# A change to a kernel

A Trainium2 kernel in raw Bass. Each change is traced through the code before it is run; then its result is given, and at the end why.

## The inputs

From the reference program:

~~~python
D_MODEL = 1024
BATCH = 1
SEQ = 512
DEPTH = 2
GRID_W = 64
CTX_LEN = 256
FOUR_GROUPS = 4
FOUR_GC = D_MODEL // 8
FOUR_WIDTH = FOUR_GROUPS * FOUR_GC
NA_HEADS = 8
NA_HEAD_DIM = D_MODEL // 16
NA_WIDTH = NA_HEADS * NA_HEAD_DIM
NA_WIN_ROWS = 8
NA_WIN_COLS = 16
POOL_SIZES = (2, 4, 8, 16)
POOL_GC = D_MODEL // len(POOL_SIZES)
MLP_HIDDEN = 4 * D_MODEL
N_MOD = 6
RMS_EPS = 1e-6
N_EVEN = (DEPTH + 1) // 2
N_ODD = DEPTH // 2
DEPTH_2 = 1
ATTN_HEAD_DIM = 64
ATTN_Q_HEADS = 16
ATTN_KV_HEADS = 2
ATTN_GROUP = ATTN_Q_HEADS // ATTN_KV_HEADS
ATTN_WIDTH = ATTN_Q_HEADS * ATTN_HEAD_DIM
ATTN_KV_WIDTH = ATTN_KV_HEADS * ATTN_HEAD_DIM
WINDOW = 128
ATTN_BLOCK = 128
HGRN_EXPAND = 128
HGRN_HEADS = D_MODEL // HGRN_EXPAND
HGRN_K = HGRN_EXPAND
HGRN_V = D_MODEL // HGRN_HEADS
HGRN_KEY_WIDTH = HGRN_HEADS * HGRN_K
HGRN_WIDTH = HGRN_HEADS * HGRN_V
CHUNK = 64
FFN_HIDDEN = -(-(8 * D_MODEL) // (3 * 256)) * 256
EPS = 1e-6
NEG_INF = -1e30
IN_WIDTH = sum(IN_SPLITS)
def setup_inputs(seed=0):
    out = dict(first_inputs(seed))
    for name, value in second_inputs(seed + 1).items():
        if name != "x":
            out[name + "_2"] = value
    return out
def setup_inputs(seed=0):
    import zlib
    import numpy as np
    out = dict(_drawn_inputs(seed))
    spreads = {}
    factors = {'norm1_g': 5.946,
     'q_norm_g': 8.0,
     'k_norm_g': 8.0,
     'rpb': 8.0,
     'norm_mix_g_2': 4.952,
     'b_in_2': 8.0,
     'attn_sinks_2': 58.927,
     'hgrn_lb_logits_2': 8.0,
     'hgrn_norm_g_2': 8.0,
     'norm_ffn_g_2': 3.247}
    for name, (base, spread) in spreads.items():
        noise = np.random.default_rng([zlib.crc32(name.encode()), seed]).standard_normal(out[name].shape)
        drawn = base * np.exp(spread * noise) if base else spread * noise
        out[name] = __import__('jax').numpy.asarray(drawn.astype(out[name].dtype))
    for name, factor in factors.items():
        out[name] = (out[name] * factor).astype(out[name].dtype)
    return out
~~~

## The kernel

This version passes the check below. Parts that the changes do not touch are left out, as marked.

~~~python
from contextlib import ExitStack
import numpy as np
import concourse.bass as bass
from concourse import mybir
F32 = mybir.dt.float32
F32R = mybir.dt.float32r
ALU = mybir.AluOpType
ACT = mybir.ActivationFunctionType
AX_X = mybir.AxisListType.X
P = 128
D = 1024
KC = D // P
S = 512
L = 256
BC = 256
# ... lines 16 to 18 left out
KB = 1024
# ... lines 20 to 25 left out
FG = 4
RAW = 4
PLAN = [("v", 2), ("k", 2), ("q", 2), ("f", 2), ("wout", 4), ("mlp0", 32), ("pool", 4), ("mlp1", 32),
        ("aq", 4), ("akv", 1), ("ga", 8), ("hgrn", 16), ("gb", 8), ("wout2", 4), ("ffn", 34)]
FIRST, _at = {}, 0
for _name, _n in PLAN:
    FIRST[_name] = _at
    _at += _n
BLOCKS = _at
# ... lines 35 to 42 stand in the diff
C_ID, C_ONH, C_ONE, C_EPS, C_EPSQ, C_ONV, C_SEL, C_END = 0, 128, 256, 257, 258, 259, 387, 389
V_G1, V_G2, V_QG, V_KG, V_MIX, V_FFN, V_FIN, V_PS, V_HG, V_BQ, V_BK, V_BGA, V_BGB, V_BHQ, V_BHF, V_BHG, V_LB, V_SINK, V_END = (
    0, 16, 32, 33, 34, 42, 50, 58, 66, 74, 82, 83, 91, 99, 107, 115, 123, 139, 155)
HG_HEADS = 8
def build_program(nc, t):
    es = ExitStack()
    with es:
        def sem(name):
            return es.enter_context(nc.semaphore(name))
        base = 16512
        def at(name, shape, dt, offset):
            return nc.alloc_sbuf_tensor_at(name, shape, dt, offset=base + offset)
        o = 0
        h = at("h", [P, KC, S], F32, o); o += 16 * KB
        uh = at("uh", [P, KC, S], F32R, o); o += 16 * KB
        ul = at("ul", [P, KC, S], F32R, o); o += 16 * KB
# ... lines 59 to 61 left out
        raw = at("raw", [P, RAW, KC, BC], F32, o); o += 32 * KB
        wh = at("wh", [P, 2, KC, BC], F32R, o); o += 16 * KB
        wl = at("wl", [P, 2, KC, BC], F32R, o); o += 16 * KB
        A = o
        o += 92 * KB
        con = at("con", [P, C_END + 3], F32, o); o += 1568
        vec = at("vec", [P, V_END + 5], F32, o); o += 640
        bmod = at("bmod", [P, 96], F32, o); o += 384
        modc = at("modc", [P, 96], F32, o); o += 384
        mx = at("mx", [P, KC, 2, 2], F32, o); o += 128
        gm = at("gm", [P, 6, KC], F32, o); o += 192
# ... lines 73 to 76 left out
        rc = at("rc", [P, 2, 4], F32, o); o += 32
# ... lines 78 to 102 left out
        sq = at("sq", [P, 2, S], F32, A + 80 * KB)
# ... lines 104 to 110 left out
        rrow = at("rrow", [P, 2, P], F32, A + 74 * KB)
        ah = at("ah", [P, KC, S], F32R, A)
        al = at("al", [P, KC, S], F32R, A + 16 * KB)
        mh = at("mh", [P, KC, S], F32R, A + 32 * KB)
        ml = at("ml", [P, KC, S], F32R, A + 48 * KB)
        rsb = at("rsb", [P, S], F32, A + 78 * KB)
        ccol = at("ccol", [P, 2], F32, A + 77 * KB)
# ... lines 118 to 123 stand in the diff
        akT = at("akT", [P, S], F32, A + 48 * KB)
        av = at("av", [P, 4, P], F32, A + 50 * KB)
# ... lines 126 to 158 left out
        bank = [nc.alloc_psum_tensor(f"bank{i}", [P, S], F32) for i in range(8)]
        raw_full = [sem(f"raw_full{i}") for i in range(RAW)]
        split_hi, split_lo = sem("split_hi"), sem("split_lo")
        bank_full = [sem(f"bank_full{i}") for i in range(4)]
        bank_free = [sem(f"bank_free{i}") for i in range(4)]
        c_in, const_in, x_in, ctx_in = sem("c_in"), sem("const_in"), [sem(f"x_in{i}") for i in range(2)], sem("ctx_in")
        modf_in = [sem(f"modf_in{i}") for i in range(8)]
        mraw_full = [sem(f"mraw_full{i}") for i in range(2)]
        mdot_done, mcol_ready, crow_full, crow_ready = sem("mdot_done"), sem("mcol_ready"), sem("crow_full"), sem("crow_ready")
        csil_ready, csilp_zero, csilp_ready, x_added, c_added, rows_full, rows_copied, mod0_full, mod0_ready, gx_ready = (
            sem("csil_ready"), sem("csilp_zero"), sem("csilp_ready"), sem("x_added"), sem("c_added"), sem("rows_full"), sem("rows_copied"),
            sem("mod0_full"), sem("mod0_ready"), sem("gx_ready"))
        sq_summed, sq_ready, sq_added, sum_full, root_ready, rstd_ready, rms_full = (
            sem("sq_summed"), sem("sq_ready"), sem("sq_added"), sem("sum_full"), sem("root_ready"), sem("rstd_ready"), sem("rms_full"))
        t_ready, uhi_ready, ulo_ready = sem("t_ready"), sem("uhi_ready"), sem("ulo_ready")
        gain_ready = sem("gain_ready")
        xhi_ready, xlo_ready, rsb_ready, first_done = sem("xhi_ready"), sem("xlo_ready"), sem("rsb_ready"), sem("first_done")
# ... lines 176 to 195 stand in the diff
        merged_ready, ga_open = sem("merged_ready"), sem("ga_open")
        GB_GATE = (gq0, sg, gq2, gq3)
        hg_in, att_zero = sem("hg_in"), sem("att_zero")
        q_sig, f_sig, k_done, f_lin, f_log = sem("q_sig"), sem("f_sig"), sem("k_done"), sem("f_lin"), sem("f_log")
        cum_ready, diff_ready, ex_done, qd_done, kd_done, qb_done, kr_done = (
            sem("cum_ready"), sem("diff_ready"), sem("ex_done"), sem("qd_done"), sem("kd_done"), sem("qb_done"), sem("kr_done"))
        krt_full, krt_copied, att_full, att_done, upd_full, st_done, oh_full = (
            sem("krt_full"), sem("krt_copied"), sem("att_full"), sem("att_done"), sem("upd_full"), sem("st_done"), sem("oh_full"))
        osq_ready, osum_full, oroot_ready, orstd_ready, on_ready, on_gated, yh_ready = (
            sem("osq_ready"), sem("osum_full"), sem("oroot_ready"), sem("orstd_ready"), sem("on_ready"), sem("on_gated"), sem("yh_ready"))
# ... lines 206 to 216 left out
        ones_v = con[:, C_ONV:C_ONV + P]
        sel = con[:, C_SEL:C_SEL + 2]
# ... lines 219 to 223 left out
        def mod(layer, j, k):
            return modc[:, 48 * layer + 8 * j + k:48 * layer + 8 * j + k + 1]
# ... lines 226 to 229 left out
        def bank_of(b, half):
            return 2 * (b % 2) + half
        def used(b, q=0, per=0):
            return b // 2 + (per // 2) * q if per else b // 2
# ... lines 234 to 239 left out
        def wait_block(eng, b, q=0, per=0):
            eng.wait_ge(bank_full[bank_of(b, 1)], used(b, q, per) + 1)
# ... lines 242 to 263 left out
        def added(name):
            return 6 * (NORM[name] - 2 - (NORM[name] > NORM["mlp1"]))
        def norm_sqs(name):
            return sqs0 if name == "ctx" else sqs1
        def norm_banks(name):
            return bank[6], bank[7]
        def gain_x(k, e):
            return gm[:, 0:2, :].rearrange("p a k -> p (a k)")[:, 2 * k + e:2 * k + e + 1]
        def mod_summed(eng, m, q=0, per=0):
            eng.wait_ge(mdot_done, 2 * (m + 1) + 2 * per * q if per else 2 * (m + 1))
        def mod_part(m):
            if MOD_EARLY <= m < MOD_MID:
# ... lines 276 to 285 stand in the diff
            if name == "x":
                eng.wait_ge(x_in[k // 4], 16)
                return
            if name == "ctx":
                eng.wait_ge(ctx_in, 16)
                return
            if name == "mlp1":
                eng.wait_ge(yp_free, k + 1)
                return
            b = H_FROM[name] + k // 2
            eng.wait_ge(bank_free[bank_of(b, k % 2)], used(b) + 1)
# ... lines 297 to 311 left out
        def _(sp):
# ... lines 313 to 375 left out
            for n in range(16):
                if n == 4:
                    sp.wait_ge(ccol_full, 1)
# ... lines 379 to 381 left out
            with sp.Fori(2, 4) as q:
                for j in range(8):
                    load(m0 + j, (t["w1_0"] if j < 4 else t["w2_0"])[4 * q + j % 4], q, 8)
                    if j >= 2:
                        load_mod(16 + j - 2, q, 6)
# ... lines 387 to 398 stand in the diff
                load(b0 + j, t["w_att2"][j])
                if j == 3:
                    wait_block(sp, b0)
                    sp.dma_start(wmask[:], t["wmask"]).then_inc(b2_in, 16)
                    sp.dma_start(bvrow[:], t["bvrow"]).then_inc(b2_in, 16)
# ... lines 404 to 428 left out
        def _(act):
            def split(b, q=0, per=0, part=None):
                s = b % RAW
                nk = chunks_of(b, per)
                if part == 1:
                    act.activation(wh[:, b % 2, nk // 2:nk], raw[:, s, nk // 2:nk], ACT.Copy).then_inc(split_hi, 4)
                    return
                act.wait_ge(raw_full[s], 16 * (b // RAW + 1) + 16 * (per // RAW) * q if per else 16 * (b // RAW + 1))
                slot, c = place(b, per)
                if (per or b >= 2) and not c:
                    act.wait_ge(bank_full[bank_of(b, 1)], used(b, q, per))
                if 2 <= b < 4:
                    act.wait_ge(ctx_full, b - 1)
                if part == 0:
                    act.activation(wh[:, b % 2, 0:nk // 2], raw[:, s, 0:nk // 2], ACT.Copy)
                    return
                act.activation(wh[:, slot, c:c + nk], raw[:, s, 0:nk], ACT.Copy).then_inc(split_hi, 4)
            def squares(name, src, ks, n=S):
                i = NORM[name]
                for k in ks:
                    h_wait(act, name, k)
                    if k >= 2:
                        act.wait_ge(sq_added, added(name) + max(k - 2, 1))
                    elif i:
                        act.wait_ge(sum_full, i)
                    act.activation(sq[:, k % 2, 0:n], src[:, k, :], ACT.Square).then_inc(sq_ready, 1)
# ... lines 455 to 483 stand in the diff
                        ins = act.activation(hi[:, k, :], tt[:, k % 2, 0:n], ACT.Identity, bias=shift(k))
                    ins.then_inc(uhi_ready, 1)
# ... lines 486 to 488 left out
            for k in range(KC):
                h_wait(act, "x", k)
                act.activation(sqx[:, k, :], h[:, k, :], ACT.Square).then_inc(sq_ready, 1)
# ... lines 492 to 597 left out
            root("mlp0")
            def mlp(layer, after):
                b0 = FIRST[f"mlp{layer}"]
                def group(q, last=False, first=False):
                    for j in range(8):
                        for half in range(2 if j < 4 else 0):
# ... lines 604 to 610 stand in the diff
                            act.wait_ge(bank_full[bi], used(b0 + j, q, 8) + 1)
                            act.wait_ge(square_ready, SQ0 + 32 * layer + m - 1 + 8 * q)
                            act.activation(r1[:, m % 2], bank[bi][:], ACT.Relu).then_inc(bank_free[bi], 1)
# ... lines 614 to 656 stand in the diff
            b0 = FIRST["aq"]
            for j in range(5):
                for half in range(2 if j < 4 else 1):
                    bi = bank_of(b0 + j, half)
                    out, col = (aqT[:, 2 * j + half, :], V_BQ + 2 * j + half) if j < 4 else (akT[:], V_BK)
                    if j == 0:
                        act.wait_ge(bank_free[bi], used(b0) + 1)
                        act.activation(out, tt[:, half], ACT.Identity, bias=vec[:, col:col + 1]).then_inc(first_done, 1)
# ... lines 665 to 836 left out
        def _(pool):
            def split(b, q=0, per=0):
                pool.wait_ge(split_hi, lows(b, 4, q, per))
                nk = chunks_of(b, per)
                slot, c = place(b, per)
                for k in range(0, nk, 2):
                    pool.tensor_tensor(wl[:, slot, c + k:c + k + 2], raw[:, b % RAW, k:k + 2], f32(wh[:, slot, c + k:c + k + 2]), ALU.subtract).then_inc(split_lo, 8 // nk)
            def add_squares(name, ks, n=S):
                i, sqs = NORM[name], norm_sqs(name)
# ... lines 846 to 899 left out
            def mlp(layer, after):
                def group(q, last=False):
                    for j in range(8):
                        split(FIRST[f"mlp{layer}"] + j + 1, q, 8)
                        if last and j > 4:
                            add_squares(after, (2 * (j - 5), 2 * (j - 5) + 1))
                with pool.Fori(0, 3) as q:
                    group(q)
                group(3, True)
                add_squares(after, (6,))
# ... lines 910 to 934 left out
        def _(pe):
# ... lines 936 to 939 left out
            def product(b, xh, xl, q=0, per=0, nk=KC, ready=None, after=None):
# ... lines 941 to 943 left out
                for k, half in order:
# ... lines 945 to 949 left out
                    if not per and not half and k % 2 == 0:
                        pe.wait_ge(split_lo, lows(b, 4 if k + 2 == nk else k // 2 + 1))
                    w = slice(P * half, P * half + P)
                    last = passes(bank[bi][:], wh[:, b % 2, k, w], wl[:, b % 2, k, w], xh[:, k, :], xl[:, k, :], k == 0, k == nk - 1)
                    if k == nk - 1:
                        last.then_inc(bank_full[bi], 1)
# ... lines 956 to 962 stand in the diff
                    bi = bank_of(b, half)
                    if b >= 2:
                        pe.wait_ge(bank_free[bi], used(b))
                    for a in range(2):
                        tok = slice(P * (2 * half + a), P * (2 * half + a) + P)
                        for k in range(nk):
                            if half == 0 and a == 0:
                                if ready:
                                    ready(first + k)
                                if k % 2 == 0:
                                    pe.wait_ge(split_lo, lows(b, k // 2 + 1 if nk == KC else 4))
                            last = passes(bank[bi][:, BC * a:BC * a + BC], uh[:, first + k, tok], ul[:, first + k, tok], wh[:, b % 2, c + k, :], wl[:, b % 2, c + k, :], k == 0, k == nk - 1)
                    last.then_inc(bank_full[bi], 1)
# ... lines 976 to 982 left out
            def row_sum(k):
                pe.wait_ge(sq_ready, 8 * NORM["mlp1"] + k + 1)
                last = rows(norm_banks("mlp1")[0], sq[:, k % 2], k == 0, k == KC - 1)
                if k < KC - 1:
                    last.then_inc(sq_summed, 1)
                return last
# ... lines 989 to 994 stand in the diff
                    pe.wait_ge(sq_added, added(name) + 6)
# ... lines 996 to 1001 stand in the diff
                pe.wait_ge(rstd_ready, i + 1)
                for a in range(n // P):
                    if name not in ("x", "ctx"):
                        last = pe.matmul(rms[:, P * a:P * a + P], ident[:, 32 * a:32 * a + 1].to_broadcast([P, P]), rrow[:, 1, :], start=True, stop=True)
                    else:
                        last = pe.matmul(rms[:, P * a:P * a + P], rc[:, 1, a:a + 1].to_broadcast([P, P]), ident, start=True, stop=True)
                last.then_inc(rms_full, 1)
            def normalise(name, n=S):
                norm_sum(name, n)
                if name not in ("x", "ctx"):
                    keep_clock(2)
                norm_spread(name, n)
                if name not in ("x", "ctx"):
                    keep_clock(8)
            def first_product(name, b):
                def ready(k):
                    if k == 2:
# ... lines 1019 to 1025 stand in the diff
                    last = pe.matmul(bank[k // 4][:, P * (k % 4):P * (k % 4) + P], csil[:, k, 0:1].to_broadcast([P, P]), ident, start=True, stop=True)
                    if k % 4 == 3:
                        last.then_inc(crow_full, 1)
# ... lines 1029 to 1104 left out
            def beside(b):
                def after(half):
# ... lines 1107 to 1208 left out
            for i in range(len(PAIRS) + 3):
                if i < len(PAIRS):
                    scores(i)
                if i >= 3:
                    values(i - 3)
# ... lines 1214 to 1237 stand in the diff
                b0, i = FIRST[f"mlp{layer}"], NORM[f"mlp{layer}"]
# ... lines 1239 to 1262 stand in the diff
                        pe.wait_ge(bank_free[bi], used(b0 + g) + 1)
                if m >= 2:
                    pe.wait_ge(yp_free, m - 1)
                w = slice(P * (m % 2), P * (m % 2) + P)
                for i in range(4):
                    lo, hi = max(0, P * i - 8), min(S, P * i + P + 8)
                    kind = 0 if i == 0 else 2 if i == 3 else 1
                    r = lo - (P * i - 8)
# ... lines 1271 to 1279 stand in the diff
            for j in range(1, 4):
                product(b0 + j, uh, ul, ready=normed("mix2") if j == 1 else None)
# ... lines 1282 to 1437 left out
            for j in range(10):
                if j < 6:
                    product(b0 + 24 + j, uh, ul)
                else:
                    product(b0 + 24 + j, ah, al, nk=6, ready=(lambda k: pe.wait_ge(z_lo, 16 + k + 1)) if j == 6 else None)
            normalise("final")
        @block.vector
        def _(dve):
            def norm_factor(name, n=S):
# ... lines 1447 to 1454 stand in the diff
            def columns_ready(u):
                dve.wait_ge(mod0_full, u + 1)
                b = bmod[:, u:u + 9:8].rearrange("p (e a) -> p e a", a=1)
                dve.tensor_tensor(mx[:, u], bank[4 + u % 2][:, 2 * P:2 * P + 4].rearrange("p (e a) -> p e a", a=2), b.to_broadcast([P, 2, 2]), ALU.add).then_inc(mod0_ready, 1)
                dve.wait_ge(mod0_ready, u + 1)
                out = gm[:, 0:2, :].rearrange("p a k -> p (a k)")[:, 2 * u:2 * u + 2]
# ... lines 1461 to 1467 stand in the diff
                        dve.wait_ge(ulo_ready, 8 * i + k - 1)
                    dve.scalar_tensor_tensor(tt[:, k % 2, 0:n], src[:, k, :], gain(k), rms[:, 0:n], ALU.mult, ALU.mult).then_inc(t_ready, 1)
                def low(k):
                    dve.wait_ge(uhi_ready, 8 * i + k + 1)
                    if shift is None:
                        ins = dve.tensor_tensor(lo[:, k, :], tt[:, k % 2, 0:n], f32(hi[:, k, :]), ALU.subtract)
                    else:
                        ins = dve.scalar_tensor_tensor(lo[:, k, :], tt[:, k % 2, 0:n], shift(k), f32(hi[:, k, :]), ALU.add, ALU.subtract)
                    ins.then_inc(ulo_ready, 1)
                if name == "x":
                    for k in range(KC):
                        scaled(k)
                        low(k)
                        if k < KC - 1:
                            columns_ready(k + 1)
                    return
                for k in range(KC + 1):
                    if k < KC:
                        scaled(k)
                    if k == 0 and name in EARLY:
                        dve.tensor_copy(rsb[:], rms[:]).then_inc(rsb_ready, 1)
                    if k:
                        low(k - 1)
# ... lines 1491 to 1497 stand in the diff
                    bi = bank_of(b, half)
# ... lines 1499 to 1505 stand in the diff
                dve.wait_ge(gain_ready, n - 1)
            def mod_dot(m, q=0, per=0):
                part, col = mod_part(m), mdot[:, m % 2]
                dve.wait_ge(mraw_full[m % 2], 16 * (m // 2 + 1) + 8 * per * q if per else 16 * (m // 2 + 1))
                for a in range(2):
                    dve.tensor_tensor_reduce(part[:, a], part[:, a], csilb[:], 1.0, 0.0, ALU.mult, ALU.add, col[:, a:a + 1]).then_inc(mdot_done, 1)
# ... lines 1512 to 1576 left out
            def normalise(i):
                dve.wait_ge(p_exp, 2 * i + 2)
                dve.reciprocal(stat[:, 9 + 10 * (i % 2), :], stat[:, 7 + 10 * (i % 2), :]).then_inc(p_recip, 1)
                dve.wait_ge(p_recip, i + 1)
                for e in range(2):
                    x = sc[:, i % 3, e, :]
                    dve.tensor_scalar(x, x, stat[:, 9 + 10 * (i % 2), e:e + 1], None, ALU.mult).then_inc(p_norm, 1)
# ... lines 1584 to 1609 left out
            for b in range(8, 12):
                if b == 11:
                    dve.wait_ge(srow_full, 1)
                    dve.tensor_copy(srow[:], bank[4][:, 0:BC]).then_inc(srow_ready, 1)
                    dve.wait_ge(ccol_full, 1)
                    dve.tensor_copy(ccol[:], bank[4][:, BC:BC + 2]).then_inc(ccol_ready, 1)
                for half in range(2):
                    add_to_h(b, 2 * (b - 8) + half, mod(0, 2, 2 * (b - 8) + half), 0)
                    if b > 8:
                        plain_lows("mlp0", (2 * (b - 9) + half,))
# ... lines 1620 to 1632 stand in the diff
                            mod_dot(16 + j, q, 6)
                        if first and j == 4:
                            dve.wait_ge(mcol_ready, 16)
                        for half in range(2):
                            m = 2 * (j % 4) + half
# ... lines 1638 to 1682 stand in the diff
            norm("mix2", h, lambda k: vec[:, V_MIX + k:V_MIX + k + 1], None, uh, ul)
            dve.wait_ge(lb_ready, 3)
            dve.tensor_scalar(lbs[:, 1, :], lbs[:, 0, :], -1.0, 1.0, ALU.mult, ALU.add).then_inc(lb_ready, 1)
            first_scale("mix2", FIRST["aq"])
            b = FIRST["aq"] + 4
            dve.wait_ge(b2_in, 32)
            dve.wait_ge(bank_full[bank_of(b, 1)], used(b) + 1)
            dve.tensor_tensor(av[:], bank[bank_of(b, 1)][:].rearrange("p (a n) -> p a n", a=4),
                              bvrow[:].rearrange("p (a n) -> p a n", a=1).to_broadcast([P, 4, P]), ALU.add).then_inc(bank_free[bank_of(b, 1)], 1)
# ... lines 1692 to 1896 left out
                hidden(24 + j, 16 + j, j)
            for j in range(6, 10):
# ... lines 1899 to 1905 stand in the diff
    rows, cols = w.shape
    return np.ascontiguousarray(w.reshape(rows // P, P, cols // BC, BC).transpose(2, 1, 0, 3))
# ... lines 1908 to 1910 left out
def layout(i):
# ... lines 1912 to 1929 left out
    aq, akv, hq, hf, hi, hg, ga, gb = (slice(x, y) for x, y in zip((0, 1024, 1280, 2304, 3328, 4352, 5376, 6400), (1024, 1280, 2304, 3328, 4352, 5376, 6400, 7424)))
# ... lines 1931 to 1979 left out
    for g, win in enumerate((2, 4, 8, 16)):
        for n in range(S):
            lo, hi = max(0, n - win // 2), min(S, n + win - win // 2)
            full[g, lo:hi, n] = 1 / (hi - lo)
            full[g, n, n] -= 1
    band = np.zeros((P, 3, FG, 144), f)
    for kind, tile in enumerate((0, 1, 3)):
        lo, hi = max(0, P * tile - 8), min(S, P * tile + P + 8)
# ... lines 1988 to 2007 left out
~~~

## The check

Each version is built for the chip and then run in the instruction-level simulator with its race detector on. The run must end, and the outputs must be finite and agree with the reference within bounds. A version can fail by a data race, a semaphore race, a deadlock, NaN or inf, wrong values, a read of memory that it has not written, or a refusal by the build. The simulator fills memory that was never written with NaN and refuses most reads of bytes that still belong to an earlier tile.

## Change 1, to the kernel above

~~~diff
--- before.py
+++ after.py
@@ -35,8 +35,11 @@
 NORM = {"x": 0, "ctx": 1, "mlp0": 2, "pool": 3, "mlp1": 4, "mix2": 5, "ffn": 6, "final": 7}
 H_FROM = {"mlp0": FIRST["wout"], "pool": FIRST["mlp0"] + 28, "mix2": FIRST["mlp1"] + 28,
           "ffn": FIRST["wout2"], "final": FIRST["ffn"] + 30}
-EARLY = {"mlp0": 0, "mix2": 1, "ffn": 2}
-THIRD = {"mlp0": FIRST["mlp0"] + 2, "mix2": FIRST["aq"] + 2, "ffn": FIRST["ffn"] + 2}
+FULL = {"x": 0, "ctx": 1, "mlp0": 2, "mlp1": 3, "mix2": 4, "ffn": 5, "final": 6}
+PLAIN = {"mlp0": 0, "pool": 1, "mlp1": 2, "mix2": 3, "ffn": 4}
+EARLY = {"mlp0": 0, "mlp1": 1, "mix2": 2, "ffn": 3}
+COLUMNS = ("x", "ctx", "pool")
+THIRD = {"mlp0": FIRST["mlp0"] + 2, "mlp1": FIRST["mlp1"] + 2, "mix2": FIRST["aq"] + 2, "ffn": FIRST["ffn"] + 2}
 MOD0, MODS = 12, 40
 DOTS0 = ((12,), (13,), (14,), (15,), (16, 17), (18, 19), (20,), (21,))
 MOD_EARLY, MOD_MID = 6, 10
@@ -118,6 +121,7 @@
         srow = at("srow", [P, BC], F32, A + 75 * KB)
         r1 = at("r1", [P, 2, S], F32, A + 64 * KB)
         v1 = at("v1", [P, 2, S], F32, A + 68 * KB)
+        prow = at("prow", [P, FG, BC], F32, A + 88 * KB)
         band = at("band", [P, 3, FG, 144], F32, A)
         zt = at("zt", [P, FG, 4, BC], F32, A + 16 * KB)
         aqT = at("aqT", [P, KC, S], F32, A + 32 * KB)
@@ -176,20 +180,21 @@
         ccol_full, ccol_ready = sem("ccol_full"), sem("ccol_ready")
         srow_full, srow_ready = sem("srow_full"), sem("srow_ready")
         ctx_full, ctx_free = sem("ctx_full"), sem("ctx_free")
-        v_copied, vwin_in, tab_in, dft_in, w4_in = (
-            sem("v_copied"), sem("vwin_in"), sem("tab_in"), sem("dft_in"), sem("w4_in"))
-        hsq_ready, hsum_full, hroot_ready, hrstd_ready, hn_done = (
-            sem("hsq_ready"), sem("hsum_full"), sem("hroot_ready"), sem("hrstd_ready"), sem("hn_done"))
+        vwin_in, tab_in, dft_in, w4_in = (
+            sem("vwin_in"), sem("tab_in"), sem("dft_in"), sem("w4_in"))
+        hsq_ready, hsum_full, hroot_ready, hrstd_ready = (
+            sem("hsq_ready"), sem("hsum_full"), sem("hroot_ready"), sem("hrstd_ready"))
         f_folded, cw_full, cw_ready, y_full, y_ready, four_full, four_hi, four_lo = (
             sem("f_folded"), sem("cw_full"), sem("cw_ready"), sem("y_full"), sem("y_ready"),
             sem("four_full"), sem("four_hi"), sem("four_lo"))
-        tm_zero, tm_half, tm_ready, s_full, smax, p_exp, p_recip, p_norm = (
-            sem("tm_zero"), sem("tm_half"), sem("tm_ready"), sem("s_full"), sem("smax"),
+        tm_zero, tm_ready, s_full, smax, p_exp, p_recip, p_norm = (
+            sem("tm_zero"), sem("tm_ready"), sem("s_full"), sem("smax"),
             sem("p_exp"), sem("p_recip"), sem("p_norm"))
         pt_full, pt_copied, o_full, o_hi, o_lo = sem("pt_full"), sem("pt_copied"), sem("o_full"), sem("o_hi"), sem("o_lo")
         square_ready, a_hi, a_lo = sem("square_ready"), sem("a_hi"), sem("a_lo")
+        prow_full, prow_ready = sem("prow_full"), sem("prow_ready")
         band_in, yp_full, yp_free = sem("band_in"), sem("yp_full"), sem("yp_free")
-        b2_in, lb_ready, akv_ready = sem("b2_in"), sem("lb_ready"), sem("akv_ready")
+        b2_in, lb_ready = sem("b2_in"), sem("lb_ready")
         s2_full, smax2, sink_in, p2_exp, p2_recip, p2_norm = (
             sem("s2_full"), sem("smax2"), sem("sink_in"), sem("p2_exp"), sem("p2_recip"), sem("p2_norm"))
         pt2_full, pt2_copied, o2_full, o2_hi, o2_lo = sem("pt2_full"), sem("pt2_copied"), sem("o2_full"), sem("o2_hi"), sem("o2_lo")
@@ -276,10 +281,12 @@
                 return (mmid0, mmid1)[m % 2][:]
             return mraw[:, m % 2]
         def plain(name):
-            return (mh, ml) if name == "mix2" else (ah, al)
+            if name == "pool":
+                return uh, ul
+            return (mh, ml) if name in ("mlp1", "mix2") else (ah, al)
         def plain_gain(name, k):
-            if name == "mlp0":
-                return gm[:, 2, k:k + 1]
+            if name in ("mlp0", "pool", "mlp1"):
+                return gm[:, NORM[name], k:k + 1]
             c = (V_MIX if name == "mix2" else V_FFN) + k
             return vec[:, c:c + 1]
         def h_wait(eng, name, k):
@@ -387,12 +394,15 @@
             b0 = FIRST["pool"]
             for g in range(FG):
                 load(b0 + g, t["w_pool"][g], nk=2)
-                if g == 2:
-                    wait_block(sp, FIRST["pool"] - 1)
-                    sp.dma_start(band[:], t["band"]).then_inc(band_in, 16)
+            wait_block(sp, FIRST["pool"] - 1)
+            sp.dma_start(band[:], t["band"]).then_inc(band_in, 16)
             b0 = FIRST["mlp1"]
             with sp.Fori(0, 4) as q:
                 for j in range(8):
+                    if j == 0:
+                        sp.wait_ge(prow_full, 2)
+                    if j == 4:
+                        sp.wait_ge(ccol_full, 2)
                     load(b0 + j, (t["w1_1"] if j < 4 else t["w2_1"])[4 * q + j % 4], q, 8)
             b0 = FIRST["aq"]
             for j in range(5):
@@ -455,29 +465,24 @@
             def plain_highs(name, ks):
                 for k in ks:
                     h_wait(act, name, k)
-                    if name == "mlp0" and k == 0:
-                        act.wait_ge(gain_ready, 1)
+                    if name in ("mlp0", "pool", "mlp1") and k == 0:
+                        act.wait_ge(gain_ready, NORM[name] - 1)
                     act.activation(plain(name)[0][:, k, :], h[:, k, :], ACT.Identity, scale=plain_gain(name, k)).then_inc(xhi_ready, 1)
             def statistics(name, ks):
                 for k in ks:
                     squares(name, h, (k,))
-                    if name in EARLY:
+                    if name in PLAIN:
                         plain_highs(name, (k,))
             def root(name, n=S):
                 i = NORM[name]
                 act.wait_ge(sum_full, i + 1)
-                out, c = (rrow[:, 0, :], P) if name not in ("x", "ctx") else (rc[:, 0, 0:n // P], n // P)
+                out, c = (rrow[:, 0, :], P) if name not in COLUMNS else (rc[:, 0, 0:n // P], n // P)
                 act.activation(out, norm_banks(name)[0][:, 0:c], ACT.Sqrt, bias=eps_col, scale=P / D).then_inc(root_ready, 1)
-            def highs(name, shift, hi, n=S, beside=None, between=None):
-                i = NORM[name]
+            def highs(name, shift, hi, n=S):
                 for k in range(KC):
-                    if beside is not None and k in (2, 3):
-                        split(beside, part=k - 2)
-                    if between is not None and k == 6:
-                        between()
                     if name in EARLY and k in (4, 5):
                         split(THIRD[name], part=k - 4)
-                    act.wait_ge(t_ready, 8 * i + k + 1)
+                    act.wait_ge(t_ready, 8 * FULL[name] + k + 1)
                     if shift is None:
                         ins = act.activation(hi[:, k, :], tt[:, k % 2, 0:n], ACT.Copy)
                     else:
@@ -604,7 +609,7 @@
                             bi, m = bank_of(b0 + j, half), 2 * j + half
                             if first and j == 0:
                                 act.wait_ge(bank_free[bi], used(b0) + 1)
-                                act.wait_ge(ccol_ready, 1)
+                                act.wait_ge(ccol_ready, layer + 1)
                                 act.wait_ge(square_ready, SQ0 + 32 * layer + m - 1)
                                 act.activation(r1[:, m % 2], tt[:, half], ACT.Relu, bias=ccol[:, half:half + 1]).then_inc(first_done, 1)
                                 continue
@@ -614,43 +619,40 @@
                         if (not last or j < 7) and not (first and j == 0):
                             split(b0 + j + 2, q, 8)
                         if last and j >= 4:
-                            if j < 7 or after not in EARLY:
+                            if j < 7:
                                 statistics(after, (2 * (j - 4), 2 * (j - 4) + 1))
                             else:
                                 statistics(after, (6,))
                                 split(b0 + 33)
                                 statistics(after, (7,))
-                if layer == 0:
-                    group(0, first=True)
-                with act.Fori(1 - layer, 3) as q:
+                group(0, first=True)
+                with act.Fori(1, 3) as q:
                     group(q)
                 group(3, True)
-                root(after)
-                if layer == 0:
-                    split(b0 + 33)
-                    split(b0 + 34)
             highs("mlp0", lambda k: mod(0, 3, k), uh)
             mlp(0, "pool")
             b0 = FIRST["pool"]
-            def pool_out(g):
-                for half in range(2):
-                    bi = bank_of(b0 + g, half)
-                    act.wait_ge(bank_full[bi], used(b0 + g) + 1)
-                    act.activation(zt[:, g, 2 * half:2 * half + 2, :], bank[bi][:].rearrange("p (a n) -> p a n", a=2), ACT.Copy).then_inc(bank_free[bi], 1)
-                if g == 0:
-                    split(b0 + 3)
-                if g >= 2:
-                    split(b0 + g + 2)
-            highs("pool", lambda k: mod(1, 0, k), uh, between=lambda: pool_out(0))
-            for g in range(1, FG):
-                pool_out(g)
-            for k in range(KC):
-                h_wait(act, "mlp1", k)
+            def shift_row(i):
+                act.wait_ge(prow_full, i + 1)
+                act.activation(prow[:, 2 * i:2 * i + 2, :], bank[4 + i][:].rearrange("p (a n) -> p a n", a=2), ACT.Copy).then_inc(prow_ready, 1)
+            split(b0 + 2)
+            shift_row(0)
+            root("pool")
+            shift_row(1)
+            split(b0 + 3)
+            def pool_squares(k):
+                plain_highs("mlp1", (k,))
                 act.wait_ge(sum_full, NORM["mlp1"]) if k < 2 else act.wait_ge(sq_summed, k - 1)
                 act.activation(sq[:, k % 2], h[:, k, :], ACT.Square).then_inc(sq_ready, 1)
+            split(FIRST["mlp1"])
+            for k in range(KC):
+                if k == 2:
+                    split(FIRST["mlp1"] + 1)
+                pool_squares(k)
             root("mlp1")
             highs("mlp1", lambda k: mod(1, 3, k), uh)
             mlp(1, "mix2")
+            root("mix2")
             highs("mix2", None, uh)
             act.wait_ge(lb_ready, 1)
             act.activation(lbs[:, 0, :], lbs[:, 0, :], ACT.Sigmoid).then_inc(lb_ready, 1)
@@ -956,7 +958,7 @@
                         if after:
                             after(half)
             def normed(name):
-                return lambda k: pe.wait_ge(ulo_ready, 8 * NORM[name] + k + 1)
+                return lambda k: pe.wait_ge(ulo_ready, 8 * FULL[name] + k + 1)
             def product_by_token(b, first=0, nk=KC, ready=None):
                 c = place(b)[1]
                 for half in range(2):
@@ -989,6 +991,7 @@
             def norm_sum(name, n=S):
                 i, sums_ = NORM[name], norm_banks(name)[0]
                 if name == "mlp1":
+                    row_sum(KC - 3)
                     row_sum(KC - 2)
                     last = row_sum(KC - 1)
                 else:
@@ -996,6 +999,15 @@
                     rows(sums_, norm_sqs(name), True, False)
                     pe.wait_ge(sq_ready, 8 * i + 8)
                     last = rows(sums_, sq[:, 1], False, True)
+                last.then_inc(sum_full, 1)
+            def pool_sum():
+                i, sqs = NORM["pool"], norm_sqs("pool")
+                pe.wait_ge(sq_added, added("pool") + 6)
+                for a in range(S // P):
+                    pe.matmul(bank[6][:, a:a + 1], sqs[:, P * a:P * a + P], ones_v[:, 0:1], start=(a == 0), stop=False, skip_group_check=True)
+                pe.wait_ge(sq_ready, 8 * i + 8)
+                for a in range(S // P):
+                    last = pe.matmul(bank[6][:, a:a + 1], sq[:, 1, P * a:P * a + P], ones_v[:, 0:1], start=False, stop=(a == S // P - 1), skip_group_check=True)
                 last.then_inc(sum_full, 1)
             def norm_spread(name, n=S):
                 i, rms = NORM[name], norm_banks(name)[1]
@@ -1019,7 +1031,7 @@
                         norm_sum(name)
                     if k == 4:
                         norm_spread(name)
-                    pe.wait_ge(xlo_ready, 8 * EARLY[name] + k + 1)
+                    pe.wait_ge(xlo_ready, 8 * PLAIN[name] + k + 1)
                 product(b, *plain(name), ready=ready)
             def silu_rows():
                 for k in range(KC):
@@ -1214,24 +1226,24 @@
                 if 2 <= i < len(PAIRS) + 2:
                     turn(i - 2)
             pe.wait_ge(p_norm, 2 * len(PAIRS))
-            def shift_rows(b):
+            def shift_rows(b, layer):
                 pe.wait_ge(raw_full[b % RAW], 16 * (b // RAW + 1))
-                pe.wait_ge(mcol_ready, 8)
+                pe.wait_ge(mcol_ready, (8, MODS)[layer])
                 for k in range(KC):
                     g = k % 4
-                    last = pe.matmul(bank[4][32 * g:32 * g + 32, 0:BC], mod(0, 3, k).to_broadcast([P, 32]), raw[:, b % RAW, k, :], start=(k < 4), stop=(k >= 4))
+                    last = pe.matmul(bank[(4, 7)[layer]][32 * g:32 * g + 32, 0:BC], mod(layer, 3, k).to_broadcast([P, 32]), raw[:, b % RAW, k, :], start=(k < 4), stop=(k >= 4))
                 last.then_inc(srow_full, 1)
-            def shift_columns():
-                pe.wait_ge(srow_ready, 1)
+            def shift_columns(layer):
+                pe.wait_ge(srow_ready, layer + 1)
                 for half in range(2):
-                    last = pe.matmul(bank[4][:, BC + half:BC + half + 1], srow[:, P * half:P * half + P], sel[:, 0:1], start=True, stop=True)
+                    last = pe.matmul(bank[(4, 7)[layer]][:, BC + half:BC + half + 1], srow[:, P * half:P * half + P], sel[:, 0:1], start=True, stop=True)
                 last.then_inc(ccol_full, 1)
             def behind(b, half):
                 if b == 11 and half == 0:
-                    shift_columns()
+                    shift_columns(0)
             for b in range(8, 12):
                 if b == 11:
-                    shift_rows(FIRST["mlp0"])
+                    shift_rows(FIRST["mlp0"], 0)
                 product(b, uh, ul, ready=(lambda k: pe.wait_ge(o_lo, max(k - 3, 1))) if b == 8 else None,
                         after=lambda half: behind(b, half))
             def mlp(layer):
@@ -1239,24 +1251,33 @@
                 def group(q, first=False):
                     for j in range(8):
                         if first and j == 0:
-                            first_product("mlp0", b0)
+                            first_product(f"mlp{layer}", b0)
                         elif j < 4:
                             product(b0 + j, uh, ul, q, 8, ready=normed(f"mlp{layer}") if j == (1 if first else 0) else None)
                         else:
                             product(b0 + j, ah, al, q, 8,
                                     ready=(lambda k: pe.wait_ge(a_lo, SQ0 + 32 * layer + k + 1 + 8 * q)) if j == 4 else None)
-                if layer == 0:
-                    group(0, True)
-                with pe.Fori(1 - layer, 4) as q:
+                group(0, True)
+                with pe.Fori(1, 4) as q:
                     group(q)
             mlp(0)
-            normalise("pool")
             b0 = FIRST["pool"]
-            for g in range(FG):
-                product_by_token(b0 + g, first=2 * g, nk=2, ready=normed("pool"))
-            pe.wait_ge(band_in, 16)
-            for m in range(KC):
+            def pool_shift():
+                pe.wait_ge(mcol_ready, MODS)
+                for g in range(FG):
+                    pe.wait_ge(raw_full[(b0 + g) % RAW], 16 * ((b0 + g) // RAW + 1))
+                    for k in range(2):
+                        last = pe.matmul(bank[4 + g // 2][:, BC * (g % 2):BC * (g % 2) + BC], mod(1, 0, 2 * g + k).to_broadcast([P, P]), raw[:, (b0 + g) % RAW, k, :],
+                                         start=(k == 0), stop=(k == 1))
+                    if g % 2:
+                        last.then_inc(prow_full, 1)
+            def pool_product(g):
+                product_by_token(b0 + g, first=2 * g, nk=2, ready=lambda k: pe.wait_ge(xlo_ready, 8 * PLAIN["pool"] + k + 1))
+            def pool_band(m):
                 g = m // 2
+                if m == 0:
+                    pe.wait_ge(band_in, 16)
+                    pe.wait_ge(prow_ready, 2)
                 if m % 2 == 0:
                     for half in range(2):
                         bi = bank_of(b0 + g, half)
@@ -1271,9 +1292,20 @@
                     last = pe.matmul(bank[4 + m % 2][:, lo:hi], zt[:, g, i, w], band[:, kind, g, r:r + hi - lo],
                                      start=(i == 0), stop=(i == 3), skip_group_check=True)
                 last.then_inc(yp_full, 1)
-                if m >= 2:
-                    row_sum(m - 2)
-            normalise("mlp1")
+                if m >= 3:
+                    row_sum(m - 3)
+            pool_shift()
+            pool_sum()
+            for g in range(3):
+                pool_product(g)
+            pool_band(0)
+            pool_band(1)
+            pool_product(3)
+            shift_rows(FIRST["mlp1"], 1)
+            for m in range(2, KC):
+                pool_band(m)
+                if m == 5:
+                    shift_columns(1)
             mlp(1)
             b0 = FIRST["aq"]
             first_product("mix2", b0)
@@ -1447,8 +1479,8 @@
                 i, c = NORM[name], n // P
                 dve.wait_ge(root_ready, i + 1)
                 if i:
-                    dve.wait_ge(rms_full, i)
-                if name not in ("x", "ctx"):
+                    dve.wait_ge(rms_full, FULL.get(name, i))
+                if name not in COLUMNS:
                     dve.reciprocal(rrow[:, 1, :], rrow[:, 0, :]).then_inc(rstd_ready, 1)
                 else:
                     dve.reciprocal(rc[:, 1, 0:c], rc[:, 0, 0:c]).then_inc(rstd_ready, 1)
@@ -1461,7 +1493,7 @@
                 dve.scalar_tensor_tensor(out, mx[:, u, 1], 1.0, vec[:, V_G1 + u:V_G1 + u + 1].to_broadcast([P, 2]), ALU.add, ALU.mult).then_inc(gx_ready, 1)
                 dve.wait_ge(gx_ready, u + 1)
             def norm(name, src, gain, shift, hi, lo, n=S):
-                i, rms = NORM[name], norm_banks(name)[1]
+                i, rms = FULL[name], norm_banks(name)[1]
                 dve.wait_ge(rms_full, i + 1)
                 def scaled(k):
                     if k >= 2:
@@ -1491,7 +1523,7 @@
             def plain_lows(name, ks):
                 hi, lo = plain(name)
                 for k in ks:
-                    dve.wait_ge(xhi_ready, 8 * EARLY[name] + k + 1)
+                    dve.wait_ge(xhi_ready, 8 * PLAIN[name] + k + 1)
                     dve.scalar_tensor_tensor(lo[:, k, :], h[:, k, :], plain_gain(name, k), f32(hi[:, k, :]), ALU.mult, ALU.subtract).then_inc(xlo_ready, 1)
             def first_scale(name, b):
                 for half in range(2):
@@ -1499,7 +1531,7 @@
                     dve.wait_ge(bank_full[bi], used(b) + 1)
                     if half == 0:
                         dve.wait_ge(rsb_ready, EARLY[name] + 1)
-                        dve.wait_ge(ulo_ready, 8 * NORM[name] + 8)
+                        dve.wait_ge(ulo_ready, 8 * FULL[name] + 8)
                     dve.tensor_tensor(tt[:, half], bank[bi][:], rsb[:], ALU.mult).then_inc(bank_free[bi], 1)
             def gain_of(n, scale, g):
                 dve.scalar_tensor_tensor(gm[:, n, :], scale, 1.0, g, ALU.add, ALU.mult).then_inc(gain_ready, 1)
@@ -1620,13 +1652,13 @@
                 if b == 8:
                     gain_of(2, modc[:, 32:40], vec[:, V_G2:V_G2 + 8])
             plain_lows("mlp0", (6, 7))
-            def mlp(layer):
+            def mlp(layer, after):
                 b0, n0 = FIRST[f"mlp{layer}"], 32 * layer
                 def group(q, last=False, first=False):
                     for j in range(8):
                         if first and j == 0:
-                            first_scale("mlp0", b0)
-                        if first:
+                            first_scale(f"mlp{layer}", b0)
+                        if first and layer == 0:
                             for m in DOTS0[j]:
                                 mod_dot(m)
                         elif layer == 0 and j < 6:
@@ -1638,45 +1670,70 @@
                             if j >= 4:
                                 add_to_h(b0 + j, m, mod(layer, 5, m), q, 8)
                                 if last and j > 4:
-                                    plain_lows("mix2", (m - 2,))
+                                    plain_lows(after, (m - 2,))
                                 continue
                             bi = bank_of(b0 + j, half)
                             dve.wait_ge(bank_free[bi], used(b0 + j, q, 8) + 1)
                             if first and j == 0:
-                                dve.wait_ge(first_done, 2 * EARLY["mlp0"] + half + 1)
+                                dve.wait_ge(first_done, 2 * EARLY[f"mlp{layer}"] + half + 1)
                             dve.wait_ge(a_lo, SQ0 + n0 + m - 1 + 8 * q)
                             dve.tensor_tensor(v1[:, m % 2], r1[:, m % 2], r1[:, m % 2], ALU.mult).then_inc(square_ready, 1)
                             dve.wait_ge(square_ready, SQ0 + n0 + m + 1 + 8 * q)
                             dve.tensor_copy(ah[:, m], v1[:, m % 2]).then_inc(a_hi, 1)
                             dve.wait_ge(a_hi, n0 + m + 1 + 8 * q)
                             dve.tensor_tensor(al[:, m], v1[:, m % 2], f32(ah[:, m]), ALU.subtract).then_inc(a_lo, 1)
+                group(0, first=True)
+                with dve.Fori(1, 3) as q:
+                    group(q)
                 if layer == 0:
-                    group(0, first=True)
-                    with dve.Fori(1, 4) as q:
-                        group(q)
-                else:
-                    with dve.Fori(0, 3) as q:
-                        group(q)
-                    group(3, last=True)
-                    plain_lows("mix2", (6, 7))
+                    dve.wait_ge(mcol_ready, 34)
+                    gain_of(3, modc[:, 56:64], vec[:, V_G1 + 8:V_G1 + 16])
+                group(3, last=True)
+                plain_lows(after, (6, 7))
             norm_factor("mlp0")
             norm("mlp0", h, lambda k: gm[:, 2, k:k + 1], lambda k: mod(0, 3, k), uh, ul)
             dve.memset(stat[:, 4, 0:1], 0.0).then_inc(square_ready, SQ0)
             dve.memset(stat[:, 4, 1:2], 0.0).then_inc(a_lo, SQ0)
-            mlp(0)
+            mlp(0, "pool")
             dve.wait_ge(mcol_ready, MODS)
-            gain_of(3, modc[:, 56:64], vec[:, V_G1 + 8:V_G1 + 16])
             gain_of(4, modc[:, 80:88], vec[:, V_G2 + 8:V_G2 + 16])
             dve.tensor_tensor(gm[:, 5, :], modc[:, 64:72], vec[:, V_PS:V_PS + 8], ALU.mult).then_inc(gain_ready, 1)
             norm_factor("pool")
-            norm("pool", h, lambda k: gm[:, 3, k:k + 1], lambda k: mod(1, 0, k), uh, ul)
-            dve.wait_ge(gain_ready, 4)
-            for m in range(KC):
+            dve.wait_ge(rstd_ready, NORM["pool"] + 1)
+            def pool_out(g):
+                if g % 2 == 0:
+                    dve.wait_ge(prow_ready, g // 2 + 1)
+                for half in range(2):
+                    b = FIRST["pool"] + g
+                    bi = bank_of(b, half)
+                    dve.wait_ge(bank_full[bi], used(b) + 1)
+                    for a in range(2):
+                        tile = 2 * half + a
+                        last = dve.scalar_tensor_tensor(zt[:, g, tile, :], bank[bi][:, BC * a:BC * a + BC], rc[:, 1, tile:tile + 1], prow[:, g, :], ALU.mult, ALU.add)
+                    last.then_inc(bank_free[bi], 1)
+            def pooled(m):
                 dve.wait_ge(yp_full, m + 1)
                 dve.scalar_tensor_tensor(h[:, m, :], bank[4 + m % 2][:], gm[:, 5, m:m + 1], h[:, m, :], ALU.mult, ALU.add).then_inc(yp_free, 1)
+            for g in range(3):
+                pool_out(g)
+            dve.wait_ge(gain_ready, 4)
+            pooled(0)
+            pooled(1)
+            plain_lows("mlp1", (0, 1))
+            pool_out(3)
+            pooled(2)
+            dve.wait_ge(srow_full, 2)
+            dve.tensor_copy(srow[:], bank[7][:, 0:BC]).then_inc(srow_ready, 1)
+            for m in range(3, KC):
+                pooled(m)
+                plain_lows("mlp1", (m - 1,))
+                if m == 6:
+                    dve.wait_ge(ccol_full, 2)
+                    dve.tensor_copy(ccol[:], bank[7][:, BC:BC + 2]).then_inc(ccol_ready, 1)
+            plain_lows("mlp1", (KC - 1,))
             norm_factor("mlp1")
             norm("mlp1", h, lambda k: gm[:, 4, k:k + 1], lambda k: mod(1, 3, k), uh, ul)
-            mlp(1)
+            mlp(1, "mix2")
             dve.tensor_tensor(lbs[:, 0, :], vec[:, V_LB:V_LB + 8], vec[:, V_LB + 8:V_LB + 16], ALU.subtract).then_inc(lb_ready, 1)
             dve.tensor_scalar(lbs[:, 2, :], vec[:, V_BHF:V_BHF + 8], -1.0, None, ALU.mult).then_inc(lb_ready, 0 + 1)
             norm_factor("mix2")
@@ -1899,7 +1956,7 @@
                 for half in range(2):
                     add_to_h(b0 + 24 + j, 2 * (j - 6) + half, None)
             norm_factor("final")
-            dve.wait_ge(rms_full, NORM["final"] + 1)
+            dve.wait_ge(rms_full, FULL["final"] + 1)
             for k in range(KC):
                 dve.scalar_tensor_tensor(fin[:, k, :], h[:, k, :], vec[:, V_FIN + k:V_FIN + k + 1], norm_banks("final")[1][:], ALU.mult, ALU.mult).then_inc(out_ready, 1)
 def blocks(w, kc=KC):
~~~

### Trace

1. Hunks in order.
   - Tables: `FULL` indexes norms that spread rms, `PLAIN` indexes norms with early hi/lo parts, `EARLY` gains mlp1, `COLUMNS` gains pool, `THIRD` gains mlp1.
   - New `prow`, 4 KiB at A+88K. Semaphores: four dropped, `prow_full` and `prow_ready` added.
   - `plain`/`plain_gain`: pool uses uh/ul, mlp1 uses mh/ml, gains are gm[2..4].
   - SP: band load moved, waits on `prow_full` and `ccol_full` added.
   - ACT: `plain_highs`, `root` and `highs` reindexed; mlp1 gets a first group; pool stage rewritten.
   - PE: `pool_sum`, `pool_shift`, `pool_band`, and `shift_rows`/`shift_columns` on bank 7.
   - DVE: `pool_out`, `pooled`, gain 3 moved before group 3, reindexed waits.

2. Space. A spans 92 KiB and `prow` ends at 92 KiB exactly; `sq` ends at 84 KiB. Whether an omitted declaration shares 88–92 KiB is not visible. The write is late in any case: PE waits `mcol_ready, MODS` before `pool_shift`, so the modulation dots have finished. `band` is 6912 B at A, `zt` is A+16..32K, mh/ml are A+32..64K: disjoint.

3. Gain 3. `mod(1,1,*)` is modc 56:64. With two columns per dot from column 16, these are m=20..23. The wait is `mcol_ready, 34`. Group 0 does m up to 21, q=1 does 22..27, q=2 does 28..33, so 34 dots exist before group 3. Is 34 reachable without group 3? The dots are; the line incrementing `mcol_ready` is left out. Gain counts: pool waits NORM-1=2, mlp1 waits 3, and gm[5] makes 4. Consistent.

4. Pool's hi/lo parts overwrite uh/ul in the last group of mlp0. Could PE still read uh? `h_wait("pool",0)` needs bank_free of block 12+28=40, freed by DVE after bank_full of 40, which PE finishes after blocks 36..39, the last uh readers. The Trainium skill states that matmuls start and complete in program order. DVE's ul write follows `xhi_ready`, hence the same chain.

5. Splits at the mlp0/pool border. Blocks 44..47 are pool, 48..79 mlp1. ACT splits 44 at j=6, 45 between statistics 6 and 7, then 46 before `root("pool")`. Formerly 46 came after `root`; did that order Pool's split of 44 before 46's write into the same wh slot? Pool's j=7 split(44) precedes its `add_squares` of 4,5, and ACT's `squares` at k=7 waits `sq_added` at added+5. That keeps the order even if 44 were split with eight chunks. Block 47 follows, then 48 waits for 46's bank_full and 49 for 47's. The split total is unchanged: 44 to 49, each once.

6. Raw lifetime. PE now reads raw directly in `pool_shift` (slots 0..3) and `shift_rows` (block 48, slot 0). Block 48 overwrites slot 0 only after `prow_full` 2, and that semaphore rises after the last shift matmul of each pair. Block 52 overwrites slot 0 at j=4, after `ccol_full` 2; `shift_columns` follows `shift_rows` on PE. Both reads are covered, and all four pool loads precede the SP wait.

7. Pool norm arithmetic. `pool_sum` starts only at a=0 in bank 6; the Trainium skill says first_mm clears the whole bank's bits on the quadrants written, so columns 1..3 overwrite, and the second pass adds. It sums sqs for k=0..6 plus sq[:,1] for k=7. The output is token per partition, giving rc[:,1,tile], which matches zt's token partitions. `root` reads four columns, the same width rc holds. `norm_factor("pool")` waits rms_full 3: x, ctx and mlp0 have given 3. DVE waits `rstd_ready` 4 before its own read.

8. Shift row. Banks 4 and 5 hold two 256-column groups each; the second group's start clears bits, not data, and the first group is complete. ACT copies each bank to prow after `prow_full`; DVE waits `prow_ready` 1 for g=0, 2 for g=2. `pool_band(0)` waits `prow_ready` 2 before writing bank 4. `scalar_tensor_tensor` has one PSUM tensor input and SBUF others: legal.

9. Run of the pool loop.
   - PE: products 0,1,2; product 2 needs bank_free 23 from `pool_out(0)`. Bands 0,1; product 3 needs `pool_out(1)`; shift rows; bands 2..7.
   - DVE: out 0,1,2, pooled 0,1, `plain_lows` 0,1, out 3, pooled 2, srow.
   - ACT: split 48 (block 46 full), highs/squares 0,1, split 49 (block 47 full), then 2.

   Does DVE's wait for xhi of 1 hold PE? No: PE is at product 3, whose bank was freed earlier. m=3: band needs yp_free 2, and row_sum(0) needs square 0. m=5: yp_free 4 from pooled(3); DVE's lows(2) needs highs(2), which precedes square 2; square 1 needs only sum_full 4. lows(4) needs highs(4), behind square(3), which waits sq_summed 2, given by row_sum(1) in band 4. m=7: yp_free 6; lows(6) sits behind square(5), which needs row_sum(3) in band 6. Last: square(7) waits sq_summed 6, given by row_sum(5) in `norm_sum`. Rows 0..4 in bands plus 5,6,7 make eight. No cycle.

10. Bank 7. `shift_rows` starts each quadrant once (k<4) and accumulates once. DVE copies after `srow_full` 2; PE writes columns after `srow_ready` 2; DVE copies ccol after `ccol_full` 2. Could `norm_spread("mlp1")` hit bank 7 during that copy? It waits rstd_ready 5, raised by a DVE reciprocal after the copy on the FIFO queue. Closed. Bank 6: row_sum(0) needs a square issued after `root("pool")` on ACT.

11. mlp1's first block. Block 48 takes mh/ml with xlo_ready 16+k+1; PLAIN is 2. ACT's `highs` splits THIRD=50 at k=4,5, and group 0 skips j=0's split, so 50 is split once. The split waits for block 48, which needs plain parts, the norm sums and, for `norm_spread`, `rstd_ready` 5, all already supplied. `norm` then uses FULL=3: t, uhi, ulo start at 24, which x, ctx and mlp0 filled. uh/ul rewrite follows rms_full 4, behind every pool product.
   first_done: mlp1 counts 3,4 after mlp0's 1,2; rsb_ready 2; ccol_ready 2. bank_free gets one increment from `first_scale` and none from the first relu. ah/al overwrite band/zt only after DVE has seen block 48 full, later than all bands.

12. Later norms. mix2 has FULL 4, PLAIN 3, EARLY 2; ffn 5, 4, 3; final waits rms_full 7. Uses of dropped semaphores or old indices in omitted lines cannot be seen. The root for mix2 is now called after `mlp(1, ...)`; pool's is called by itself. `sum_full` still counts one per norm, pool included, so `i+1` holds.

13. Weighing. No printed line shows a cycle, race or stale read. The riskiest new access is PE's direct read of raw slot 0 for block 48, closed by `sp.wait_ge(ccol_full, 2)` at j=4; next is the reuse of uh/ul, closed by `h_wait`. What remains open is unprinted: the increments behind `mcol_ready` 34 and the neighbours of `prow`. The forecast is a pass.

Verdict before the run: it passes the check (chance of passing: 77 in 100).

### Result

The version passed the check. It also gave the right result on a Trainium2 chip.

## Why change 1 passed

A near version read memory that it had not written, or went out of bounds:

~~~text
RuntimeError: Attempt to read data for sbuf tensor mraw_82 (id: 39) accessed memory that's potentially conflicting with
  - ml_106 (line 57, 
~~~

From that version to this one:

~~~diff
--- before.py
+++ after.py
@@ -1659,5 +1659,5 @@
                         if first and j == 0:
                             first_scale(f"mlp{layer}", b0)
-                        if first:
+                        if first and layer == 0:
                             for m in DOTS0[j]:
                                 mod_dot(m)
~~~

The change makes layer 1 of the DVE code run `group(0, first=True)`, which earlier only layer 0 did. The easiest break sits inside that group: the modulation dots in `DOTS0[j]`. The line that keeps it right is `if first and layer == 0:`; `elif layer == 0 and j < 6:` already excludes layer 1.

The near version had only `if first:`. In layer 1 its first dot is m=12 at j=0. That is at or above `MOD_MID`=10, so `mod_part` returns `mraw[:, m % 2]`. The wait `mraw_full` for 16 * (m // 2 + 1) was met in layer 0 and holds nothing back. By then the bytes belong to `ml`: the change gives mlp1 `(mh, ml)`, `plain_lows("mlp1", ...)` writes it, and `first_scale` waits for the block that consumes it. The message names that pair, a read of `mraw_82` against `ml_106`; that the reader is `mod_dot` is likely, since the gate is the only line that differs. The address of `mraw` is left out, so the overlap comes from the message. The deciding rule, that bytes owned by a later tile may not be read under the old name, comes from the statement of the check and the message. What the stray dots would do on a chip is not run.

The rest holds: `raw` slot 0 is kept until `ccol_full` 2.

The trace in hindsight. No single step decided the forecast; steps 4 to 11 closed the reuse of uh/ul, the raw slots, the band loop, bank 7 and mlp1's first block, and their recounted numbers agree. The trace missed the risk that the near version shows: step 1 omits the `layer == 0` gate, step 3 treats the dots of layer 0 only, and step 11 walks mlp1's first block without asking whether `DOTS0` runs again. Step 13 names raw slot 0 as riskiest instead. Steps 2, 3 and 12 rested on left-out lines: the neighbours of `prow`, the increments of `mcol_ready`, and uses of dropped semaphores. The result settles these three for the check and gave a right result on the chip.

To carry over. When a code path written for one layer is opened to a second, list every side job inside it and check whether its source buffer still holds that data there, since a wait on a count that was met in the first layer protects nothing.
